# Odd-layer mixer and its closing projection: column-packed low-rank gate projection, narrower diagonal-chunk score matmuls, earlier weight splits for the next FFN

A Trainium2 kernel in Tile, reviewed for correctness before it was run.

## The reference

~~~python
import math
import jax
import jax.numpy as jnp
from jax import lax
import numpy as np
D_MODEL = 1024
BATCH = 1
SEQ = 256
DEPTH = 2
CTX_LEN = 256
GRID_W = 64
N_EVEN = (DEPTH + 1) // 2
N_ODD = DEPTH // 2
ALPHA = (2.0 * DEPTH) ** 0.25
BETA = (8.0 * DEPTH) ** -0.25
N_MOD = 9
D_FF = 2816
LN_EPS = 1e-6
D_FOURIER = D_MODEL // 2
FOURIER_GROUPS = 8
D_HYENA = D_MODEL // 2
HY_ORDER = 2
HY_SHORT = 3
HY_EMB = 33
HY_HID = 64
HY_FAST_DECAY = 0.3
HY_SLOW_DECAY = 1.5
HY_TARGET = 1e-2
EV_IN = D_FOURIER + (HY_ORDER + 1) * D_HYENA
CHUNK = 64
GLA_HEADS = 4
GLA_DK = D_MODEL // 16
GLA_DV = D_MODEL // 8
GLA_RANK = 16
GLA_TAU = 16.0
D_GLA = GLA_HEADS * GLA_DV
HG_HEADS = 4
HG_D = 128
D_HG = HG_HEADS * HG_D
OD_SIZES = (GLA_HEADS * GLA_DK, GLA_HEADS * GLA_DK, D_GLA, D_GLA, GLA_RANK, GLA_RANK,
            D_HG, D_HG, D_HG, D_HG, D_HG)
OD_IN = sum(OD_SIZES)
kernel_name = 'hybrid_fourier_hyena_gla_hgrn2_prefix_dit'
def _split(p, sizes):
    idx = np.cumsum(np.array(sizes))[:-1].tolist()
    return jnp.split(p, idx, axis=-1)
def _ln(x):
    xf = x.astype(jnp.float32)
    mu = jnp.mean(xf, axis=-1, keepdims=True)
    var = jnp.mean(jnp.square(xf - mu), axis=-1, keepdims=True)
    return (xf - mu) * lax.rsqrt(var + LN_EPS)
def _modulate(x, shift, scale):
    return (_ln(x) * (1.0 + scale) + shift).astype(x.dtype)
def _post_ln(x, y, g, b):
    z = ALPHA * x.astype(jnp.float32) + y.astype(jnp.float32)
    return (_ln(z) * g + b).astype(x.dtype)
def _rms_heads(o, g):
    of = o.astype(jnp.float32)
    return of * lax.rsqrt(jnp.mean(jnp.square(of), axis=-1, keepdims=True) + LN_EPS) * g
def _ffn_sublayer(x, shift, scale, gate, w_in, w_out, g, b):
    a, u = jnp.split(_modulate(x, shift, scale) @ w_in, 2, axis=-1)
    y = (jax.nn.silu(a) * u) @ w_out
    return _post_ln(x, 0.5 * gate * y, g, b)
def _fourier_mix(a):
    B, L, C = a.shape
    ag = a.astype(jnp.float32).reshape(B, L, FOURIER_GROUPS, C // FOURIER_GROUPS)
    y = jnp.fft.fft2(ag, axes=(1, 3), norm='ortho').real
    return y.reshape(B, L, C).astype(a.dtype)
def _short_conv(u, w, b):
    up = jnp.pad(u, ((0, 0), (1, 1), (0, 0)))
    return up[:, :-2] * w[0] + up[:, 1:-1] * w[1] + up[:, 2:] * w[2] + b
def _hyena_filters(L, w1, b1, w2, b2, w3, freq):
    f32 = jnp.float32
    t = jnp.linspace(0.0, 1.0, L, dtype=f32)[:, None]
    bands = (HY_EMB - 1) // 2
    fr = jnp.linspace(1e-4, bands - 1, bands, dtype=f32)[None, :]
    idx = jnp.arange(L, dtype=f32)[:, None]
    w = 2.0 * math.pi * idx * fr / L
    z = jnp.concatenate([t, jnp.cos(w), -jnp.sin(w)], axis=-1)
    hdn = jnp.sin(freq * (z @ w1 + b1))
    hdn = jnp.sin(freq * (hdn @ w2 + b2))
    h = (hdn @ w3).astype(f32).reshape(L, 2, HY_ORDER, D_HYENA)
    deltas = jnp.abs(jnp.linspace(math.log(HY_TARGET) / HY_SLOW_DECAY,
                                  math.log(HY_TARGET) / HY_FAST_DECAY, D_HYENA, dtype=f32))
    h = h * jnp.exp(-t * deltas)[:, None, None, :]
    fwd, bwd = h[:, 0], h[:, 1]
    k = jnp.concatenate([fwd, jnp.zeros((1, HY_ORDER, D_HYENA), f32), jnp.flip(bwd[1:], axis=0)], axis=0)
    return k / (jnp.sum(jnp.abs(k), axis=0, keepdims=True) + 1e-6)
def _fft_conv(z, k):
    L = z.shape[1]
    Z = jnp.fft.rfft(z, n=2 * L, axis=1)
    K = jnp.fft.rfft(k, n=2 * L, axis=0)
    return jnp.fft.irfft(Z * K[None], n=2 * L, axis=1)[:, :L]
def _hyena(u, conv_w, conv_b, w1, b1, w2, b2, w3, freq, skip):
    L = u.shape[1]
    u = _short_conv(u, conv_w, conv_b)
    v, x1, x2 = jnp.split(u, 3, axis=-1)
    k = _hyena_filters(L, w1, b1, w2, b2, w3, freq)
    z = v.astype(jnp.float32)
    z = x1 * (_fft_conv(z, k[:, 0]) + z * skip[0])
    z = x2 * (_fft_conv(z, k[:, 1]) + z * skip[1])
    return z.astype(u.dtype)
def _even_mixer(h, w_in, w_out, conv_w, conv_b, w1, b1, w2, b2, w3, freq, skip):
    p = h @ w_in
    a, u = p[..., :D_FOURIER], p[..., D_FOURIER:]
    y = jnp.concatenate([_fourier_mix(a), _hyena(u, conv_w, conv_b, w1, b1, w2, b2, w3, freq, skip)], axis=-1)
    return y @ w_out
def _chunked_gla(q, k, v, g, s0):
    dt = v.dtype
    B, L, H, dk = q.shape
    dv = v.shape[-1]
    n = L // CHUNK
    blk = lambda a: a.astype(jnp.float32).reshape(B, n, CHUNK, H, a.shape[-1])
    q, k, v, g = blk(q), blk(k), blk(v), blk(g)
    G = jnp.cumsum(g, axis=2)
    G_last = G[:, :, -1:]
    q_in = q * jnp.exp(G)
    k_in = k * jnp.exp(-G)
    k_out = k * jnp.exp(G_last - G)
    att = jnp.einsum('bnihd,bnjhd->bnhij', q_in, k_in)
    upto_self = jnp.tril(jnp.ones((CHUNK, CHUNK), dtype=bool))
    att = jnp.where(upto_self, att, 0.0)
    o_intra = jnp.einsum('bnhij,bnjhv->bnihv', att, v)
    def step(S, inp):
        qc, kc, vc, dc = inp
        o = jnp.einsum('bihd,bhdv->bihv', qc, S)
        S = dc[..., None] * S + jnp.einsum('bjhd,bjhv->bhdv', kc, vc)
        return S, o
    xs = (jnp.moveaxis(q_in, 1, 0), jnp.moveaxis(k_out, 1, 0), jnp.moveaxis(v, 1, 0),
          jnp.moveaxis(jnp.exp(G_last[:, :, 0]), 1, 0))
    S, o_inter = lax.scan(step, s0.astype(jnp.float32), xs)
    o = o_intra + jnp.moveaxis(o_inter, 0, 1)
    return o.reshape(B, L, H, dv).astype(dt), S
def _final_state(k, v, g):
    G = jnp.cumsum(g.astype(jnp.float32), axis=1)
    w = jnp.exp(G[:, -1:] - G)
    return jnp.einsum('blhd,blhv->bhdv', k.astype(jnp.float32) * w, v.astype(jnp.float32))
def _flip(a):
    return jnp.flip(a, axis=1)
def _scan_two_way(lat, ctx, need_ctx_out):
    q, kf, gf, kb, gb, v = lat
    cq, ckf, cgf, ckb, cgb, cv = ctx
    B, _, H, dk = kf.shape
    dv = v.shape[-1]
    if need_ctx_out:
        s0 = jnp.zeros((B, H, dk, dv), jnp.float32)
        co_f, sf = _chunked_gla(cq, ckf, cv, cgf, s0)
        co_b, sb = _chunked_gla(_flip(cq), _flip(ckb), _flip(cv), _flip(cgb), s0)
        co = co_f + _flip(co_b)
    else:
        sf = _final_state(ckf, cv, cgf)
        sb = _final_state(_flip(ckb), _flip(cv), _flip(cgb))
        co = None
    o_f, _ = _chunked_gla(q, kf, v, gf, sf)
    o_b, _ = _chunked_gla(_flip(q), _flip(kb), _flip(v), _flip(gb), sb)
    return o_f + _flip(o_b), co
def _odd_mixer(h, hc, w_in, w_out, a_up, a_b, gla_g, lb, hg_g, need_ctx_out):
    B, L, _ = h.shape
    rows = L // GRID_W
    def to_col(a):
        return a.reshape((B, rows, GRID_W) + a.shape[2:]).swapaxes(1, 2).reshape(a.shape)
    def from_col(a):
        return a.reshape((B, GRID_W, rows) + a.shape[2:]).swapaxes(1, 2).reshape(a.shape)
    def features(u):
        lead = u.shape[:2]
        heads = lambda a, H: a.reshape(lead + (H, -1))
        qc, kc, vc, rc, af, ab, qd, ffl, fbl, idd, gd = _split(u @ w_in, OD_SIZES)
        q = heads(qc, GLA_HEADS) * (GLA_DK ** -0.5)
        k = heads(kc, GLA_HEADS)
        v = heads(vc, GLA_HEADS)
        gf = heads(jax.nn.log_sigmoid((af @ a_up[0] + a_b[0]).astype(jnp.float32)) / GLA_TAU, GLA_HEADS)
        gb = heads(jax.nn.log_sigmoid((ab @ a_up[1] + a_b[1]).astype(jnp.float32)) / GLA_TAU, GLA_HEADS)
        ff = lb + (1.0 - lb) * jax.nn.sigmoid(ffl.astype(jnp.float32))
        fb = lb + (1.0 - lb) * jax.nn.sigmoid(fbl.astype(jnp.float32))
        gla = (q, k, gf, k, gb, v)
        hg = (heads(qd, HG_HEADS), heads(1.0 - ff, HG_HEADS), heads(jnp.log(ff), HG_HEADS),
              heads(1.0 - fb, HG_HEADS), heads(jnp.log(fb), HG_HEADS), heads(idd, HG_HEADS))
        return gla, hg, heads(rc, GLA_HEADS), heads(gd, HG_HEADS)
    lat_gla, lat_hg, r, g = features(h)
    ctx_gla, ctx_hg, rc, gc = features(hc)
    o_gla, co_gla = _scan_two_way(lat_gla, ctx_gla, need_ctx_out)
    o_hg, co_hg = _scan_two_way(tuple(to_col(a) for a in lat_hg), ctx_hg, need_ctx_out)
    o_hg = from_col(o_hg)
    def readout(og, oh, r_, g_):
        yg = _rms_heads(og, gla_g) * jax.nn.silu(r_.astype(jnp.float32))
        yh = _rms_heads(oh.astype(jnp.float32) * jax.nn.sigmoid(g_.astype(jnp.float32)), hg_g)
        y = jnp.concatenate([yg.reshape(og.shape[:2] + (D_GLA,)), yh.reshape(oh.shape[:2] + (D_HG,))], axis=-1)
        return y.astype(h.dtype) @ w_out
    y = readout(o_gla, o_hg, r, g)
    yc = readout(co_gla, co_hg, rc, gc) if need_ctx_out else None
    return y, yc
def setup_inputs(seed: int = 0) -> dict:
    key = jax.random.key(seed)
    ks = iter(jax.random.split(key, 28))
    D = D_MODEL
    def nrm(shape, scale):
        return jax.random.normal(next(ks), shape, jnp.float32) * scale
    return {
        'x': nrm((BATCH, SEQ, D), 1.0),
        'c': nrm((BATCH, D), 1.0),
        'ctx': nrm((BATCH, CTX_LEN, D), 1.0),
        'c_ctx': nrm((D,), 1.0),
        'mod_w': nrm((DEPTH, D, N_MOD * D), D ** -0.5),
        'mod_b': nrm((DEPTH, N_MOD * D), 0.02),
        'ffn_w_in': nrm((DEPTH, 2, D, 2 * D_FF), D ** -0.5),
        'ffn_w_out': nrm((DEPTH, 2, D_FF, D), D_FF ** -0.5 * BETA),
        'ln_g': 1.0 + nrm((DEPTH, 3, D), 0.02),
        'ln_b': nrm((DEPTH, 3, D), 0.02),
        'ev_w_in': nrm((N_EVEN, D, EV_IN), D ** -0.5),
        'ev_w_out': nrm((N_EVEN, D_FOURIER + D_HYENA, D), (D_FOURIER + D_HYENA) ** -0.5 * BETA),
        'hy_conv_w': nrm((N_EVEN, HY_SHORT, 3 * D_HYENA), HY_SHORT ** -0.5),
        'hy_conv_b': nrm((N_EVEN, 3 * D_HYENA), 0.02),
        'hy_w1': nrm((N_EVEN, HY_EMB, HY_HID), HY_EMB ** -0.5),
        'hy_b1': nrm((N_EVEN, HY_HID), 0.02),
        'hy_w2': nrm((N_EVEN, HY_HID, HY_HID), HY_HID ** -0.5),
        'hy_b2': nrm((N_EVEN, HY_HID), 0.02),
        'hy_w3': nrm((N_EVEN, HY_HID, 2 * HY_ORDER * D_HYENA), HY_HID ** -0.5),
        'hy_freq': 1.0 + nrm((N_EVEN, HY_HID), 0.02),
        'hy_skip': nrm((N_EVEN, HY_ORDER, D_HYENA), 1.0),
        'od_w_in': nrm((N_ODD, D, OD_IN), D ** -0.5),
        'od_w_out': nrm((N_ODD, D_GLA + D_HG, D), (D_GLA + D_HG) ** -0.5 * BETA),
        'gla_a_up': nrm((N_ODD, 2, GLA_RANK, GLA_HEADS * GLA_DK), GLA_RANK ** -0.5),
        'gla_a_b': nrm((N_ODD, 2, GLA_HEADS * GLA_DK), 0.02),
        'gla_norm_g': 1.0 + nrm((N_ODD, GLA_DV), 0.02),
        'hg_lb': nrm((DEPTH, D_HG), 0.1),
        'hg_norm_g': 1.0 + nrm((N_ODD, HG_D), 0.02),
    }
def reference(x, c, ctx, c_ctx, mod_w, mod_b, ffn_w_in, ffn_w_out, ln_g, ln_b,
              ev_w_in, ev_w_out, hy_conv_w, hy_conv_b, hy_w1, hy_b1, hy_w2, hy_b2, hy_w3, hy_freq, hy_skip,
              od_w_in, od_w_out, gla_a_up, gla_a_b, gla_norm_g, hg_lb, hg_norm_g):
    B = x.shape[0]
    sm = jax.nn.softmax(hg_lb.astype(jnp.float32), axis=0)
    lower_bounds = jnp.cumsum(sm, axis=0) - sm[0]
    xc = ctx
    for i in range(DEPTH):
        last = i == DEPTH - 1
        odd = i % 2 == 1
        ctx_used = odd or not last
        j = i // 2
        m = (jax.nn.silu(c) @ mod_w[i] + mod_b[i]).reshape(B, N_MOD, 1, D_MODEL)
        mc = (jax.nn.silu(c_ctx) @ mod_w[i] + mod_b[i]).reshape(N_MOD, D_MODEL)
        x = _ffn_sublayer(x, m[:, 0], m[:, 1], m[:, 2], ffn_w_in[i, 0], ffn_w_out[i, 0], ln_g[i, 0], ln_b[i, 0])
        if ctx_used:
            xc = _ffn_sublayer(xc, mc[0], mc[1], mc[2], ffn_w_in[i, 0], ffn_w_out[i, 0], ln_g[i, 0], ln_b[i, 0])
        h = _modulate(x, m[:, 3], m[:, 4])
        if odd:
            hc = _modulate(xc, mc[3], mc[4])
            y, yc = _odd_mixer(h, hc, od_w_in[j], od_w_out[j], gla_a_up[j], gla_a_b[j], gla_norm_g[j],
                               lower_bounds[i], hg_norm_g[j], not last)
        else:
            ev = (ev_w_in[j], ev_w_out[j], hy_conv_w[j], hy_conv_b[j], hy_w1[j], hy_b1[j],
                  hy_w2[j], hy_b2[j], hy_w3[j], hy_freq[j], hy_skip[j])
            y = _even_mixer(h, *ev)
            yc = _even_mixer(_modulate(xc, mc[3], mc[4]), *ev) if not last else None
        x = _post_ln(x, m[:, 5] * y, ln_g[i, 1], ln_b[i, 1])
        x = _ffn_sublayer(x, m[:, 6], m[:, 7], m[:, 8], ffn_w_in[i, 1], ffn_w_out[i, 1], ln_g[i, 2], ln_b[i, 2])
        if not last:
            xc = _post_ln(xc, mc[5] * yc, ln_g[i, 1], ln_b[i, 1])
            xc = _ffn_sublayer(xc, mc[6], mc[7], mc[8], ffn_w_in[i, 1], ffn_w_out[i, 1], ln_g[i, 2], ln_b[i, 2])
    return x
_drawn_inputs = setup_inputs
def setup_inputs(seed=0):
    import zlib
    import numpy as np
    out = dict(_drawn_inputs(seed))
    spreads = {}
    factors = {'ctx': 2.955,
     'hy_conv_b': 6.292,
     'hy_b1': 8.0,
     'hy_b2': 8.0,
     'hy_freq': 8.0,
     'gla_a_b': 8.0,
     'gla_norm_g': 8.0,
     'hg_lb': 5.137,
     'hg_norm_g': 8.0}
    for name, (base, spread) in spreads.items():
        noise = np.random.default_rng([zlib.crc32(name.encode()), seed]).standard_normal(out[name].shape)
        drawn = base * np.exp(spread * noise) if base else spread * noise
        out[name] = jnp.asarray(drawn.astype(out[name].dtype))
    for name, factor in factors.items():
        out[name] = (out[name] * factor).astype(out[name].dtype)
    return out
~~~

## The kernel before

This version passed the check below.

Parts that the change does not touch are left out, as marked.

~~~python
from contextlib import ExitStack
import numpy as np
import concourse.bass as bass
import concourse.tile as tile
from concourse import mybir
from concourse._compat import with_exitstack
F32 = mybir.dt.float32
F32R = mybir.dt.float32r
BF16 = mybir.dt.bfloat16
I32 = mybir.dt.int32
AF = mybir.ActivationFunctionType
ALU = mybir.AluOpType
PSUM = bass.MemoryType.PSUM
DRAM = bass.MemoryType.DRAM
P = 128
D = 1024
KD = D // P
L = 256
NT = 4
T = 512
FF = 2816
KF = FF // P
ALPHA = 4.0 ** 0.25
EPS = 1e-6
MAGIC = 12582912.0
TWO_PI = 2.0 * np.pi
# ... lines 27 to 29 left out
PI_F = float(np.nextafter(np.float32(np.pi), np.float32(0)))
GATE_ROW = {(0, 2): 0, (0, 5): 1, (0, 8): 2, (1, 2): 3, (1, 5): 4, (1, 8): 5}
COL_OF = {0: 0, 1: 1, 3: 2, 4: 3, 6: 4, 7: 5}
class Stream:
    def __init__(self, nc, pool, tag, bufs, spare, ahead_load, ahead_split):
# ... lines 35 to 38 left out
        self.ahead_load, self.ahead_split = ahead_load, ahead_split
    def add(self, src, split=True, spare=False, pool=False):
        self.units.append((src, split, spare, pool))
    def load_to(self, i):
        while self.n_load <= min(i, len(self.units) - 1):
# ... lines 44 to 47 left out
            else:
                w = self.pool.tile([P, 1024], F32, tag=self.tag, name=f"{self.tag}{j}", bufs=self.bufs)
# ... lines 50 to 52 left out
    def split_to(self, i):
        while self.n_split <= min(i, len(self.units) - 1):
# ... lines 55 to 57 left out
            if split:
# ... lines 59 to 61 left out
                else:
                    hi = self.pool.tile([P, 1024], F32R, tag="whi", name=f"whi{j}")
                    lo = self.pool.tile([P, 1024], F32R, tag="wlo", name=f"wlo{j}")
# ... lines 65 to 67 left out
            self.n_split += 1
    def split_spare(self, i):
        while self.n_split <= i and self.n_split < len(self.units) and self.units[self.n_split][2]:
            self.split_to(self.n_split)
    def get(self, limit=1 << 30):
        i = self.pos
        self.split_to(max(i, min(i + self.ahead_split, limit - 1)))
# ... lines 75 to 78 left out
G = {}
SEEN = {}
# ... lines 81 to 84 left out
class Flags:
    def get(self, n, d):
        return g_("F" + n, int(FL0.get(n, d)))
FL = Flags()
ORDER = """
X M M h R h X M F F M M h M m M p0 M h R p0 M p0 X h W h p1 m p1 p0 f p1 X f f F m M m f M M f m M p1 M M f p0 p1 m m w m m f m R m m t00 w f R t00 F x x p2 p3 t10 t10 c f x p2 p3 x m p2 p2 m f m p3 t20 m m p2 f t20 f f x m p3 M w c x m m f t30 t30 f w m f f m m p3 m t01 t01 x x t31 t11 t21 x t11 t21 x t31 w x x d0 d0 f x x d2 R f x d1 d2 d2 R w x d1 d0 d3 d1
"""
EVEN = """
# ... lines 93 to 96 left out
def kernel_body(ctx: ExitStack, tc: tile.TileContext, a, out, stop=None):
    nc = tc.nc
    pe, act, dve, gp, sy = nc.tensor, nc.scalar, nc.vector, nc.gpsimd, nc.sync
    cp = ctx.enter_context(tc.tile_pool(name="cp", bufs=1))
    wp = ctx.enter_context(tc.tile_pool(name="wp", bufs=3))
    sp = ctx.enter_context(tc.tile_pool(name="sp", bufs=31))
    hp = ctx.enter_context(tc.tile_pool(name="hp", bufs=1))
    tp = ctx.enter_context(tc.tile_pool(name="tp", bufs=4))
    ps = ctx.enter_context(tc.tile_pool(name="ps", bufs=8, space=PSUM))
    dp = ctx.enter_context(tc.tile_pool(name="dp", bufs=1, space=DRAM))
    ctx.enter_context(tc.manual_schedule())
    count = [0]
    def S(shape, dt=F32, name="s"):
        count[0] += 1
        return sp.tile(shape, dt, tag="s", name=f"{name}{count[0]}")
    def H(shape, dt=F32, name="h"):
        count[0] += 1
        return tp.tile(shape, dt, tag="h", name=f"{name}{count[0]}", bufs=5)
    def Q(shape, name="q", dt=F32):
        count[0] += 1
        return tp.tile(shape, dt, tag="q", name=f"{name}{count[0]}", bufs=24)
    def PS(name="ps"):
        count[0] += 1
        return ps.tile([P, 512], F32, tag="ps", name=f"{name}{count[0]}")
# ... lines 121 to 163 left out
    ident = cp.tile([P, P], F32, name="ident")
    sel = cp.tile([P, 2, 4], F32, name="sel")
    modb = cp.tile([P, 2, 9, 2, 8], F32, name="modb")
    ones = cp.tile([P, P], F32, name="ones")
    mhalf = cp.tile([P, 1], F32, name="mhalf")
    modc = cp.tile([P, 2, 6, 2, 8], F32, name="modc")
    cst = cp.tile([P, 8, 32], F32, name="cst")
    cc = cp.tile([P, 8, 2], F32, name="cc")
    gate_d = dp.tile([6, 2, D], F32, name="gate_d")
    kf_d = dp.tile([2, 2, P, 2, 512], F32, name="kf_d")
# ... lines 174 to 219 left out
    X = {}
# ... lines 221 to 327 left out
    def new_hT():
        t = hp.tile([P, KD, 2, T], F32R, tag="hT", name=f"hT{count[0]}")
# ... lines 330 to 377 left out
    def mm3(o, wh, wl, xh, xl, start, stop):
        pe.matmul(o, lhsT=wh, rhs=xh, start=start, stop=False)
        pe.matmul(o, lhsT=wh, rhs=xl, start=False, stop=False)
        pe.matmul(o, lhsT=wl, rhs=xh, start=False, stop=stop)
    def fm_unit(o, view=lambda x: x):
        hi, lo = ws.get()
        for k in range(KD):
            mm3(o, hi[:, P * k:P * k + P], lo[:, P * k:P * k + P], view(hT[k][:, 0, :]), view(hT[k][:, 1, :]), k == 0, k == KD - 1)
    def tok_mm(y, w, lhs, k, t, nk):
        hh, hl = lhs(k, t)
        for h in range(2):
            c = slice(512 * h, 512 * h + 512)
            mm3(y[h], hh, hl, w[0][:, c], w[1][:, c], k == 0, k == nk - 1)
    def tok_out(lhs, nk, tiles, fill=None, tail=0, done=None, cuts=None, hmajor=False):
        cols = {t: [slice(0, 512), slice(512, 1024)] for t in tiles}
        if cuts:
# ... lines 394 to 423 left out
    def tm_mm(y, w, kp, t):
        for kk in range(2):
# ... lines 426 to 428 left out
            mm3(y, x[:, 0], x[:, 1], w[0][:, c], w[1][:, c], k == 0, k == KD - 1)
    def tm_head(tiles, done, n=1):
        w = {}
        todo = None
# ... lines 433 to 474 left out
    TAIL = 6
# ... lines 476 to 484 left out
    def ffn(l, i, extra=(), head=None):
        hs = [{0: S([P, 2, 2, L], F32R, name="hh")} for s in range(2)]
        def done(t, y):
            h = H([P, 256], name="ht")
            act.activation(h, y[:, 0:256], AF.Silu)
# ... lines 490 to 514 left out
    def ffn_close(l, i, hs, nxt):
        ln = []
        loads = load_ln(ln, l, 2 * i, GATE_ROW[l, 8 if i else 2])
        def lhs(k, t):
            h = hs[t // 2][k // 2][:, k % 2]
            c = slice(P * (t % 2), P * (t % 2) + P)
            return h[:, 0, c], h[:, 1, c]
        def fill(k):
            if k % 2:
                hs[0].pop(k // 2)
# ... lines 525 to 534 left out
        bg.append(alternate(closing(0, y[0]), closing(1, y[1])))
        def done(t, y):
            if t == 3:
                hs.clear()
# ... lines 539 to 542 left out
            now.append(t)
        def fill(k):
            if now:
                step(g_(f"{k0}s3", 1))
# ... lines 547 to 556 left out
    cw = cp.tile([P, 12, 4], F32, name="cw")
# ... lines 558 to 602 left out
    def spectrum(o, hd, w3, win, cs, skip, T=None):
# ... lines 604 to 683 left out
        for c, e in todo:
# ... lines 685 to 696 left out
            yield
    def combine(o, c, kk):
        d = H([P, 512], name="kd")
        gp.tensor_tensor(d, *((kk[:, 1], kk[:, 0]) if c else (kk[:, 0], kk[:, 1])), op=ALU.subtract)
# ... lines 701 to 719 left out
    def even_mixer():
# ... lines 721 to 846 left out
        def over_channels():
            M = 129
            for f in range(4):
                if f % 2 == 0:
                    yr.append(S([P, 2, T], name="yr"))
                pa = PS("py")[:, 0:2 * M + 2].rearrange("p (s t) -> p s t", s=2)
                pb = PS("py")[:, 0:2 * P].rearrange("p (s t) -> p s t", s=2)
                q, m = pq.pop(f), con["four_f"]
                mm3(pa, m[:, 0, 0, 0], m[:, 0, 1, 0], q[:, 0, :, 0:M + 1], q[:, 1, :, 0:M + 1], True, True)
                mm3(pb, m[:, 0, 0, 1], m[:, 0, 1, 1], q[:, 0, :, P:], q[:, 1, :, P:], True, True)
                yield
                y = yr[f // 2][:, f % 2].rearrange("p (s t) -> p s t", s=2)
                act.copy(y[:, :, 0:M], pa[:, :, 0:M])
                dve.tensor_tensor(y[:, :, :128:-1], y[:, :, 1:128], pb[:, :, 1:], op=ALU.subtract)
                dve.tensor_tensor(y[:, :, 1:128], y[:, :, 1:128], pb[:, :, 1:], op=ALU.add)
                yield
        def fourier():
            for f in range(4):
                split(hT[f][:, 0], hT[f][:, 1], yr[f // 2][:, f % 2], gp if g_(f"fp{f}", 1) else dve)
                yield
        def to_yt(s):
            for g in range(2):
                pt = PS("pt")
                for f in range(2):
                    for e in range(2):
                        pe.transpose(pt[:, 256 * f + P * e:256 * f + P * e + P],
                                     z2[s][:, e, P * (2 * g + f):P * (2 * g + f) + P], ident)
                yield
                y = hT["all"][:, 4 + 2 * g:6 + 2 * g, :, L * s:L * s + L]
                y = y.rearrange("p k c (i e) -> p k c e i", e=2)
                split(y[:, :, 0], y[:, :, 1], pt.rearrange("p (f e i) -> p f e i", f=2, e=2))
                yield
        def renew():
            hT.clear()
            new_hT()
            yield
# ... lines 883 to 897 left out
                yield
        before, after = EVEN.split("|")
        run(go(before.split()))
        return go(after.split())
    lbc = cp.tile([P, 4, 2], F32, name="lbc")
    lbb = cp.tile([P, 2, 4], F32, name="lbb")
    def lower_bound():
        b = lbb
        mx = Q([P, 4], name="mx")
        dve.tensor_tensor(mx, b[:, 0], b[:, 1], op=ALU.max)
        e = Q([P, 2, 4], name="le")
        for i in range(2):
            dve.tensor_tensor(e[:, i], b[:, i], mx, op=ALU.subtract)
        act.activation(e, e, AF.Exp)
        sm = Q([P, 4], name="sm")
        dve.tensor_tensor(sm, e[:, 0], e[:, 1], op=ALU.add)
        dve.reciprocal(sm, sm)
        for i in range(2):
            dve.tensor_tensor(e[:, i], e[:, i], sm, op=ALU.mult)
        lb = Q([P, 4], name="lbv")
        dve.tensor_tensor(lb, e[:, 0], e[:, 1], op=ALU.add)
        dve.tensor_tensor(lb, lb, e[:, 0], op=ALU.subtract)
        dve.tensor_scalar(lbc[:, :, 1], lb, -0.5, 0.5, op0=ALU.mult, op1=ALU.add)
        dve.tensor_tensor(lbc[:, :, 0], lb, lbc[:, :, 1], op=ALU.add)
        yield
    def queue_odd():
        for f in range(17):
            ws.add(a["od_fm"][f], True, f < g_("SPN", 4), g_(f"qoi{f}", int(f in (1, 3, 4) or f > 5 and f % 2 == 1)))
        for n in range(4):
            for kp in range(4):
                ws.add(a["od_tm"][n, kp], True, n == 3, g_(f"qot{n}{kp}", kp % 2))
        for k in range(KD):
            ws.add(a["od_out"][P * k:P * k + P, :], True, k < 5, g_(f"qoo{k}", int(k < 5)))
    def odd_mixer():
        ab_c = Q([P, 2, 2], name="abc")
        sy.dma_start(out=ab_c, in_=a["gla_a_b"])
        aup = H([32, 2, 256], name="aup")
        sy.dma_start(out=aup, in_=a["gla_up"])
        reset = []
        for d in range(2):
            t = S([P, 2 * T], name="reset")
            sy.dma_start(out=t, in_=a["scan_reset"][d:d + 1, :].to_broadcast([P, 2 * T]))
            reset.append(t)
        masks = H([P, 2, P], I32, name="masks")
        sy.dma_start(out=masks, in_=a["masks"])
        def scan_view(t):
            return t.rearrange("p (w r) -> p r w", r=4)
        def raster(t):
            return t.rearrange("p (r w) -> p r w", r=4)
        F = [[None] * 3, [None] * 3]
        K = [[None] * 3, [None] * 3]
        G = [[None] * 3, [None] * 3]
        q = [None] * 3
        V = [{}, {}]
        def fm_lat(n):
            o = PS("ql")[:, 0:L]
            hi, lo = ws.get()
            for k in range(KD):
                x = hT[k][:, :, 0:L]
                mm3(o, hi[:, P * k:P * k + P], lo[:, P * k:P * k + P], x[:, 0], x[:, 1], k == 0, k == KD - 1)
            step(n)
            return o
        qs = S([P, 4, L], name="qh")
        for i in range(4):
            o = fm_lat(g_(f"o{i}", 2))
            act.copy(scan_view(qs[:, i]), raster(o))
            if i == g_("od2", 0):
                due(2)
            if i == g_("of", 3):
                flush()
        q[1], q[2] = qs[:, 0:2], qs[:, 2:4]
        q[0] = S([P, 2, L], name="qg")
        for i in range(2):
            o = fm_lat(2)
            act.activation(q[0][:, i], o, AF.Copy, scale=0.125)
            due(3)
        az = []
        for i in range(2):
            z = S([P, 2, 512], name="az")
            gp.memset(z, 0.0)
            az.append(z)
        pab = PS("pab")
        fm_unit(pab)
        ab = H([32, T], name="ab")
        act.copy(ab, pab[0:32, :])
        E, U = [], []
        def gla_exp():
            for d in range(2):
                xb = S([P, 2, T], name="xb")
                for f in range(2):
                    pg = PS("pg")
                    pe.matmul(pg, lhsT=aup[:, d, P * f:P * f + P], rhs=ab, start=True, stop=True)
                    act.activation(xb[:, f], pg, AF.Identity, bias=ab_c[:, d, f:f + 1])
                    yield
                t = F[d][0] = S([P, 2, T], name="fg")
                dve.tensor_scalar_min(t, xb, 0.0)
                dve.scalar_tensor_tensor(xb, t, 2.0, xb, op0=ALU.mult, op1=ALU.subtract)
                E.append(xb)
                yield
            for d in range(2):
                act.activation(E[d], E[d], AF.Exp)
                yield
                u = S([P, 2, T], name="gu")
                dve.tensor_scalar_add(u, E[d], 1.0)
                dve.scalar_tensor_tensor(E[d], u, 1.0, E[d], op0=ALU.subtract, op1=ALU.subtract)
                U.append(u)
                yield
                gp.tensor_tensor(F[d][0], F[d][0], E[d], op=ALU.add)
                yield
            E.clear()
        def gla_log(d):
            act.activation(U[d], U[d], AF.Ln)
# ... lines 1010 to 1030 left out
        for d in range(2):
            for i in range(4):
                j = 1 + i // 2
                pf = PS("pf")
                fm_unit(pf)
                step(g_(f"of{d}{i}", 2))
                if i % 2 == 0:
                    F[d][j] = S([P, 2, T], name="ff")
                    K[d][j] = S([P, 2, T], name="kk")
                ff, kk = F[d][j][:, i % 2], K[d][j][:, i % 2]
                act.activation(scan_view(ff[:, 0:L]), raster(pf[:, 0:L]), AF.Tanh, scale=0.5)
                act.activation(ff[:, L:], pf[:, L:], AF.Tanh, scale=0.5)
                dve.tensor_scalar(ff, ff, lbc[:, i, 1:2], lbc[:, i, 0:1], op0=ALU.mult, op1=ALU.add)
                gp.tensor_scalar(kk, ff, -1.0, 1.0, op0=ALU.mult, op1=ALU.add)
        flush()
        bg.extend([zipped(log_scan(0, j), log_scan(1, j)) for j in (1, 2)])
# ... lines 1047 to 1049 left out
        for i in range(2):
            pk = PS("pk")
            fm_unit(pk)
            step(g_(f"ok{i}", 3))
            act.copy(kg[:, i], pk)
        QK, XX, KC, DT, ST = {}, {}, {}, {}, {}
        turn = [0]
        def operands(d, j):
# ... lines 1058 to 1078 left out
            for f in range(2):
                act.activation(ec[:, f], g[:, f, L:], AF.Exp, bias=g[:, f, lc:lc + 1], scale=-1.0)
            qk = S([P, 2, 2, L], name="qk")
            dve.tensor_tensor(qk[:, 0], qt, e[:, 0], op=ALU.mult)
            dve.tensor_tensor(qk[:, 1], kl, e[:, 1], op=ALU.mult)
            yield
            xx = S([P, 2, 2, L], name="xx")
            gp.tensor_copy(chv(xx[:, 0], c0), chv(qk[:, 0], c0))
            gp.tensor_copy(chv(xx[:, 1], c1), chv(qk[:, 1], c1))
            dve.tensor_tensor(chv(xx[:, 0], c1), chv(qk[:, 0], c1), last(e[:, 0], c0).to_broadcast([P, 2, 2, 64]), op=ALU.mult)
            dve.tensor_tensor(chv(xx[:, 1], c0), chv(kl, c0), m, op=ALU.mult)
            yield
            kc = S([P, 2, 384], name="kc")
            dve.tensor_tensor(kc[:, :, 0:L], kt[:, :, L:], ec, op=ALU.mult)
            kb = kc[:, :, L:].rearrange("p f (c i) -> p f c i", c=2)
            dve.tensor_tensor(kb[:, :, c0], chv(xx[:, 1], c0)[:, :, tb], last(e[:, 0], c1)[:, :, tb].to_broadcast([P, 2, 64]), op=ALU.mult)
            dve.tensor_tensor(kb[:, :, c1], chv(kl, c1)[:, :, tb], m2, op=ALU.mult)
            dt = Q([P, 2, 1], name="dt")
            dve.tensor_tensor(dt, last(e[:, 0], c0)[:, :, tb], last(e[:, 0], c1)[:, :, tb], op=ALU.mult)
            QK[d, j], XX[d, j], KC[d, j], DT[d, j] = qk, xx, kc, dt
            G[d][j] = None
            K[d][j] = None
            yield
        def states(d, j):
# ... lines 1103 to 1105 left out
            for f in range(2):
                for tt in range(2):
                    pe.transpose(pt[:, 256 * f + P * tt:256 * f + P * tt + P], kc[:, f, P * tt:P * tt + P], ident)
                pe.transpose(pb[:, P * f:P * f + P], kc[:, f, L:], ident)
            kT = S([P, 6, P], name="kT")
            act.copy(kT[:, 0:4], pt.rearrange("p (n c) -> p n c", n=4))
            act.copy(kT[:, 4:6], pb[:, 0:256].rearrange("p (n c) -> p n c", n=2))
            yield
            yield
            yield
            pu = PS("pu")
            for f in range(2):
                for n in range(2 if j == 0 else 1):
                    r = slice(64 * n, 64 * n + 64) if j == 0 else slice(0, P)
                    hd = 2 * f + n if j == 0 else 2 * (j - 1) + f
                    vc = slice(P * hd, P * hd + P)
                    for tt in range(2):
                        pe.matmul(pu[r, P * f:P * f + P], lhsT=kT[:, 2 * f + tt, r], rhs=v[2 + tt][:, vc], start=tt == 0, stop=tt == 1)
                    pe.matmul(pu[r, 256 + P * f:256 + P * f + P], lhsT=kT[:, 4 + f, r], rhs=v[tb][:, vc], start=True, stop=True)
            st = S([P, 2, 2, P], name="st")
            act.copy(st[:, 0].rearrange("p f v -> p (f v)"), pu[:, 0:256])
            yield
            for f in range(2):
                dve.scalar_tensor_tensor(st[:, 1, f], st[:, 0, f], dt[:, f], pu[:, 256 + P * f:256 + P * f + P], op0=ALU.mult, op1=ALU.add)
            ST[d, j] = st
            KC[d, j] = None
            yield
        def attend(j, tt):
            v = V[min(j, 1)]
            lst = [(2 * h + f, f, slice(64 * h, 64 * h + 64), 2 * f + h) for h in range(2) for f in range(2)] if j == 0 else \
                [(f, f, slice(0, P), 2 * (j - 1) + f) for f in range(2)]
            nh = len(lst)
            pa = [[PS("pF") for _ in range(nh // 2)] for _ in range(2)]
            for n, f, r, hd in lst:
                for d in range(2):
                    qk, xx = QK[d, j], XX[d, j]
                    for c in (d, 1 - d):
                        kk = (qk if c == d else xx)[r, 1, f, P * tt:P * tt + P]
                        pe.matmul(pa[d][n // 2][:, P * (n % 2) + 64 * c:P * (n % 2) + 64 * c + 64], lhsT=kk,
                                  rhs=qk[r, 0, f, P * tt + 64 * c:P * tt + 64 * c + 64], start=True, stop=True)
            yield
            z = az[turn[0] % 2]
            turn[0] += 1
            for d in range(2):
                for h in range(nh // 2):
                    dve.copy_predicated(z[:, d, 256 * h:256 * h + 256].rearrange("p (n i) -> p n i", i=P),
                                        masks[:, d:d + 1, :].to_broadcast([P, 2, P]),
                                        pa[d][h][:, 0:256].rearrange("p (n i) -> p n i", i=P))
            am = H([P, 512], name="am")
            dve.tensor_tensor(am[:, 0:P * nh], z[:, 0, 0:P * nh], z[:, 1, 0:P * nh], op=ALU.add)
            yield
            yield
            po = [PS("po") for _ in range(nh // 2)]
            for n, f, r, hd in lst:
                oc = po[n // 2][:, P * (n % 2):P * (n % 2) + P]
                pe.matmul(oc, lhsT=am[:, P * n:P * n + P], rhs=v[tt][:, P * hd:P * hd + P], start=True, stop=False)
                for d in range(2):
                    s = 0 if (d == 0) == (tt == 0) else 1
                    pe.matmul(oc, lhsT=XX[d, j][r, 0, f, P * tt:P * tt + P], rhs=ST[d, j][r, s, f, :],
                              start=False, stop=d == 1)
            if j == 0:
                for h in range(2):
                    act.copy(OG[:, tt].rearrange("p (f h v) -> p h f v", f=2, h=2)[:, h],
                             po[h][:, 0:256].rearrange("p (f v) -> p f v", f=2))
            else:
                act.copy(OH[:, tt, 256 * (j - 1):256 * j], po[0][:, 0:256])
            if tt:
                for d in range(2):
                    QK[d, j] = XX[d, j] = ST[d, j] = None
            yield
        def tm_group(tiles, n):
            y = {t: PS("tm") for t in tiles}
            for kp in range(4):
                w = ws.get()
                for t in tiles:
                    tm_mm(y[t], w, kp, t)
                    step(n)
# ... lines 1183 to 1191 left out
        for t in range(2):
            act.copy(vl[:, t], y[t])
        permute(vp, vl)
        for t in range(2):
            act.copy(vc[:, t], y[2 + t])
            V[1][t], V[1][2 + t] = vp[:, t], vc[:, t]
        OG = S([P, 2, 512], name="OG")
        OH = S([P, 2, 512], name="OH")
# ... lines 1200 to 1205 left out
        for t in range(2):
            act.copy(gl_[:, t], y[t])
            act.copy(gc_[:, t], y[2 + t])
            V[0][t], V[0][2 + t] = gl_[:, t], gc_[:, t]
        gn = H([P, 2, P], name="gn")
        for n, g in enumerate(("gla_norm_g", "hg_norm_g")):
            gp.dma_start(out=gn[:, n], in_=a[g].to_broadcast([P, P]))
        def norm_heads(o, tt, gain):
# ... lines 1214 to 1221 left out
            for h in range(4):
                c = slice(P * h, P * h + P)
                dve.scalar_tensor_tensor(o[:, tt, c], o[:, tt, c], r[:, h:h + 1], gain(h), op0=ALU.mult, op1=ALU.mult)
            yield
# ... lines 1226 to 1286 left out
    def ffn_lat(l, i):
        hs = {}
        def chunk():
            y = [PS("ya"), PS("yb")]
            for kp in range(4):
                w = ws.get()
                for t in range(2):
                    tm_mm(y[t], w, kp, t)
                step(1)
            return y
        def gated(c, t, pa, pu, n):
            if t == 0:
                for f in range(0, n, 2):
                    hs[2 * c + f // 2] = S([P, 2, 2, L], F32R, name="hl")
            h = H([P, 512], name="ht")
            act.activation(h[:, 0:P * n], pa, AF.Silu)
            dve.tensor_tensor(h[:, 0:P * n], h[:, 0:P * n], pu, op=ALU.mult)
            return to_features(slice(P * t, P * t + P), [hs[2 * c + f] for f in range(n // 2)], h)
        bg.append(tm_head((0, 1), lambda t, pa, pu: gated(0, t, pa, pu, 4), 2))
        bg.append(mods([(1, 8)]))
        for c in range(1, 5):
            pa = chunk()
            pu = chunk()
            bg[0:0] = [gated(c, t, pa[t], pu[t], 4) for t in range(2)]
        p = chunk()
        bg[0:0] = [gated(5, t, p[t][:, 0:256], p[t][:, 256:512], 2) for t in range(2)]
        flush()
        def lhs(k, t):
            b = hs[k // 2][:, k % 2]
            return b[:, 0, P * t:P * t + P], b[:, 1, P * t:P * t + P]
# ... lines 1317 to 1319 left out
        def final(t, y):
            key[0] = "z"
            if t == 0:
                yield from post_ln(t, y, gates[0], g, b, 2 * ALPHA, 4 * EPS, True)
                sy.dma_start(out=out[0, 0:P, :], in_=X[t])
                return
# ... lines 1326 to 1328 left out
            for p in y:
                c = slice(c0, c0 + p.shape[-1])
                dve.tensor_tensor(z[:, c], p, gates[0][:, c], op=ALU.mult)
                yield
# ... lines 1333 to 1341 left out
            rpow(rstd, mv[:, 1:2], 4 * EPS)
            yield
            for h in range(2):
                c = slice(512 * h, 512 * h + 512)
                dve.scalar_tensor_tensor(z[:, c], z[:, c], mv[:, 0:1], g[:, c], op0=ALU.subtract, op1=ALU.mult)
            yield
            for h in range(2):
                c = slice(512 * h, 512 * h + 512)
                dve.scalar_tensor_tensor(x1[:, c], z[:, c], rstd, b[:, c], op0=ALU.mult, op1=ALU.add)
                (act if h else sy).dma_start(out=out[0, P * t:P * t + P, c], in_=x1[:, c])
                yield
        def done(t, y):
            f = final(t, y)
            if t:
                for _ in range(3):
                    next(f)
            bg.append(f)
        tok_out(lhs, KF, (0, 1), lambda k: step(2 if k < KF - TAIL else 1), TAIL, done,
                [slice(0, 512), slice(512, 768), slice(768, 1024)])
        flush()
    def mixer_close(l, tiles, nxt):
        ln = []
        run(load_ln(ln, l, 1, GATE_ROW[l, 5], tiles[-1] // 2 + 1))
        g, b, gates = ln
        def lhs(k, t):
            return hT[k][:, 0, P * t:P * t + P], hT[k][:, 1, P * t:P * t + P]
        def done(t, y):
            if t == tiles[-1]:
                ws.split_spare(ws.pos + g_(f"{k0}a", 3))
                flush()
            else:
                ws.split_spare(ws.pos + g_(f"{k0}A{t}", 0))
                older.append(t - 1)
            if t == tiles[0]:
                key[0] = k0
            bg.append(close(t, y, gates[t // 2], g, b, ALPHA, EPS, nxt, True))
        k0 = f"m{l}"
        def fill(k):
            step(g_(f"{k0}s", 2))
            if k == g_(f"{k0}k", 5) and older:
                due(older.pop())
        older = []
        tok_out(lhs, KD, tiles, fill, KD, done, None, g_(f"{k0}h", 0))
    def dump_hT():
        for k in range(KD):
            o = H([P, T], name="o")
            dve.tensor_tensor(o, hT[k][:, 0].bitcast(F32), hT[k][:, 1].bitcast(F32), op=ALU.add)
            sy.dma_start(out=out[k], in_=o)
    def dump_X():
        for t in range(NT):
            sy.dma_start(out=out[t], in_=X[t])
    sy.dma_start(out=cc, in_=a["c_cols"])
    gp.memset(cst, 0.0)
    dve.memset(mhalf, -0.5)
    dve.memset(ones, 1.0)
    act.activation(cst[:, :, 0:2], cc, AF.Silu)
    queue_ffn(0, 0)
    queue_even()
    queue_ffn(0, 1)
    queue_ffn(1, 0)
    queue_odd()
    queue_ffn_lat(1, 1)
    fo = filter_operands()
    hid = next(fo)
    act.dma_start(out=ident, in_=a["ident"])
    xT = {}
    def load_x(t):
        X[t] = S([P, D], name="x")
        sy.dma_start(out=X[t], in_=a["x"][P * t:P * t + P, :])
    def prepare(t):
# ... lines 1412 to 1414 left out
        for g in range(2):
            c = slice(512 * g, 512 * g + 512)
            if FL.get(f"xT{t}{g}", t < 2):
                dve.tensor_copy(xT[t][:, c], transposed(g, st[t]))
            else:
                act.copy(xT[t][:, c], transposed(g, st[t]))
            yield
    def first_mods():
        for h in range(2):
            for m in range(2):
                pm = PS("pm")
                for k in range(KD):
                    if k % 2 == 0:
                        w = ms.get().rearrange("p (k c) -> p k c", k=2)
                    for j in range(4):
                        pe.matmul(pm[32 * j:32 * j + 32, 0:P], lhsT=cst[:, k, :], rhs=w[:, k % 2, P * j:P * j + P],
                                  start=k == 0, stop=k == KD - 1, tile_position=(0, 32 * j))
                    if k % 2:
                        yield
                rr = H([P, P], name="modr")
                act.copy(rr, pm[:, 0:P])
                yield
                pt = PS("pt")
                pe.matmul(pt[:, 0:8], lhsT=rr, rhs=sel.rearrange("p s j -> p (s j)"), start=True, stop=True)
                dve.scalar_tensor_tensor(modc[:, 0, COL_OF[m], :, 4 * h:4 * h + 4], pt[:, 0:8].rearrange("p (s j) -> p s j", s=2),
                                         float(m), modb[:, 0, m, :, 4 * h:4 * h + 4], op0=ALU.add, op1=ALU.add)
                yield
    for h in range(2):
        for m in range(2):
            for kk in range(4):
                src = a["mod_w0"][256 * kk:256 * kk + 256, D * m + 512 * h:D * m + 512 * h + 512]
                ms.add(src.rearrange("(k p) c -> p k c", k=2), False)
    first = first_mods()
    def W(shape, name):
        count[0] += 1
        tag = {"fb": "whi", "s2": "wlo", "ab": "wlo", "kk": "whi"}[name]
        return wp.tile(shape, F32, tag=tag, name=f"{name}{count[0]}")
    act.dma_start(out=sel, in_=a["sel"])
# ... lines 1453 to 1459 left out
    def split_cs():
        for i in range(2):
            split(cs[:, i, 0], cs[:, i, 1], con["dft"][:, i], gp if FL.get(f"c{i}", 1) else dve)
            yield
    def split_w():
        for i in range(6):
            ws.split_to(i)
            yield
    wm = PS("wm")
# ... lines 1469 to 1500 left out
    go(order[:order.index("x")])
    def head(tiles, done):
        y = {}
        def units():
# ... lines 1505 to 1558 left out
def lay_out(inputs):
# ... lines 1560 to 1564 left out
    o["mod_w0"] = i["mod_w"][0][:, 0:2 * D]
    o["mod_w"] = i["mod_w"].reshape(2, D, 9, KD, P).transpose(0, 2, 3, 4, 1)
    o["c_rows"] = np.stack([i["c"][0], i["c_ctx"]])
    o["mod_bias"] = np.broadcast_to(i["mod_b"].reshape(2, 9, 1, 8, P), (2, 9, 2, 8, P)).transpose(4, 0, 1, 2, 3)
# ... lines 1569 to 1574 left out
    o["ln_g"], o["ln_b"] = i["ln_g"], i["ln_b"]
    o["ffn_in"] = i["ffn_w_in"].reshape(2, 2, KD, P, 2, KF, P).transpose(0, 1, 5, 4, 3, 2, 6).reshape(2, 2, KF, 2, P, 1024)
    o["ffn_out"] = i["ffn_w_out"]
    pairs = lambda w: w.reshape(4, 2, P, 512).transpose(0, 2, 1, 3).reshape(4, P, 1024)
    o["ev_tm"] = pairs(i["ev_w_in"][0][:, :512])
    o["ev_in"] = i["ev_w_in"][0][:, 512:].reshape(KD, P, 12, P).transpose(2, 1, 0, 3).reshape(12, P, 1024)
    o["ev_out"] = i["ev_w_out"][0]
    o["hy_conv"] = np.concatenate([i["hy_conv_w"][0], i["hy_conv_b"]], 0).reshape(4, 12, P).transpose(2, 1, 0)
# ... lines 1583 to 1599 left out
    o["dft"] = cs.transpose(1, 0, 2, 3).astype(f32)
    o["idft"] = (cs.transpose(3, 0, 2, 1) / L).astype(f32)
    ang = TWO_PI * np.outer(np.arange(64), np.arange(64)) / 64
    four = np.zeros((P, 2, P))
    for g in range(2):
        c = slice(64 * g, 64 * g + 64)
        four[c, 0, c], four[c, 1, c] = np.cos(ang), -np.sin(ang)
    o["four_f"] = four.astype(f32)[:, None]
    ang = TWO_PI * np.outer(np.arange(L), np.arange(L)) / L
    m = np.concatenate([np.cos(ang)[:, 0:129], np.sin(ang)[:, 1:128]], 1) / 128
    m = m.astype(f32).reshape(2, 64, 2, L).transpose(0, 2, 1, 3)
    o["four_t"] = m.reshape(2, P, L).transpose(1, 0, 2)[:, None]
    od = i["od_w_in"][0]
    cols = [1568 + P * n for n in range(4)] + [0, P] + [1536] + [2080 + P * n for n in range(8)] + [256, 384]
    o["od_fm"] = np.stack([od[:, c:c + P].reshape(KD, P, P).transpose(1, 0, 2).reshape(P, 1024) for c in cols])
    o["od_tm"] = np.stack([pairs(od[:, c:c + 512]) for c in (3104, 512, 3616, 1024)])
    o["od_out"] = np.concatenate([i["od_w_out"][0][512:], i["od_w_out"][0][:512]])
    w = i["ffn_w_in"]
    o["ffn_head"] = np.stack([[pairs(np.concatenate([w[l, n, :, 0:256], w[l, n, :, FF:FF + 256]], 1)) for n in range(2)] for l in range(2)])
    w = w[1, 1]
    parts = []
    for c in range(5):
        parts += [w[:, 512 * c:512 * c + 512], w[:, FF + 512 * c:FF + 512 * c + 512]]
    parts.append(np.concatenate([w[:, 2560:FF], w[:, FF + 2560:]], 1))
    o["ffn_tm"] = np.stack([pairs(m) for m in parts])
    up = np.zeros((32, 2, 256), f32)
    up[0:16, 0], up[16:32, 1] = i["gla_a_up"][0]
    o["gla_up"] = up
    o["gla_a_b"] = i["gla_a_b"][0].reshape(2, 2, P).transpose(2, 0, 1)
    o["gla_norm_g"], o["hg_norm_g"] = i["gla_norm_g"], i["hg_norm_g"]
    o["hg_lb"] = i["hg_lb"].reshape(2, 4, P).transpose(2, 0, 1)
    reset = np.ones((2, 2, T), f32)
    reset[0][:, [0, 64, 128, 192, 256]] = 0
    reset[1][:, [63, 127, 191, 255, 511]] = 0
    o["scan_reset"] = reset.reshape(2, 2 * T)
    jj, ii = np.arange(P)[:, None], np.arange(P)[None]
    o["masks"] = np.stack([jj <= ii, jj >= ii], 1).astype(np.int32)
    return {k: np.ascontiguousarray(v) for k, v in o.items()}
def build(nc, arrays, out_shape, stop=None):
    aps = {n: nc.dram_tensor(f"in_{n}_dram", v.shape, mybir.dt.from_np(v.dtype), kind="ExternalInput").ap()
           for n, v in arrays.items()}
    out = nc.dram_tensor("out_0_dram", out_shape, F32, kind="ExternalOutput").ap()
    with tile.TileContext(nc) as tc:
        kernel_body(tc, aps, out, stop)
def kernel(**inputs):
    import concourse.bacc as _bacc
    from concourse.bass_utils import run_bass_kernel_spmd as _run
    nc = _bacc.Bacc("TRN2", target_bir_lowering=False, num_devices=1)
    arrays = lay_out(inputs)
    build(nc, arrays, (1, L, D))
    r = _run(nc, [{f"in_{n}_dram": v for n, v in arrays.items()}], core_ids=[0])
    return r.results[0]["out_0_dram"]
~~~

## The change

The low-rank gate projection needs only 32 output columns. It now takes its weights unsplit in fp32, spreads the eight K-chunks over four column groups of the PE array, and lets a four-times replicated `gla_up` add the partial sums. In attention, the score matmul of a query chunk whose keys lie only in that same chunk is limited to those 64 key rows, and the GLA heads skip one pipeline pause. In the last mixer's closing projection, weights are split ahead during the first tile and the output halves are taken one after the other, so the next FFN starts sooner.

~~~diff
--- before.py
+++ after.py
@@ -921,18 +921,18 @@
         dve.tensor_tensor(lbc[:, :, 0], lb, lbc[:, :, 1], op=ALU.add)
         yield
     def queue_odd():
         for f in range(17):
-            ws.add(a["od_fm"][f], True, f < g_("SPN", 4), g_(f"qoi{f}", int(f in (1, 3, 4) or f > 5 and f % 2 == 1)))
+            ws.add(a["od_fm"][f], f != 6, f < g_("SPN", 4), g_(f"qoi{f}", int(f in (1, 3, 4) or f > 5 and f % 2 == 1)))
         for n in range(4):
             for kp in range(4):
                 ws.add(a["od_tm"][n, kp], True, n == 3, g_(f"qot{n}{kp}", kp % 2))
         for k in range(KD):
             ws.add(a["od_out"][P * k:P * k + P, :], True, k < 5, g_(f"qoo{k}", int(k < 5)))
     def odd_mixer():
         ab_c = Q([P, 2, 2], name="abc")
         sy.dma_start(out=ab_c, in_=a["gla_a_b"])
-        aup = H([32, 2, 256], name="aup")
+        aup = H([P, 2, 256], name="aup")
         sy.dma_start(out=aup, in_=a["gla_up"])
         reset = []
         for d in range(2):
             t = S([P, 2 * T], name="reset")
@@ -976,11 +976,16 @@
             z = S([P, 2, 512], name="az")
             gp.memset(z, 0.0)
             az.append(z)
         pab = PS("pab")
-        fm_unit(pab)
-        ab = H([32, T], name="ab")
-        act.copy(ab, pab[0:32, :])
+        w = ws.get()
+        for n in range(2):
+            for k in range(KD):
+                j = k % 4
+                pe.matmul(pab[32 * j:32 * j + 32, :], lhsT=w[:, P * k:P * k + 32], rhs=hT[k][:, n, :].bitcast(F32),
+                          start=n == 0 and k < 4, stop=n == 1 and k >= 4, tile_position=(0, 32 * j))
+        ab = H([P, T], name="ab")
+        act.copy(ab, pab)
         E, U = [], []
         def gla_exp():
             for d in range(2):
                 xb = S([P, 2, T], name="xb")
@@ -1139,12 +1144,14 @@
             for n, f, r, hd in lst:
                 for d in range(2):
                     qk, xx = QK[d, j], XX[d, j]
                     for c in (d, 1 - d):
-                        kk = (qk if c == d else xx)[r, 1, f, P * tt:P * tt + P]
-                        pe.matmul(pa[d][n // 2][:, P * (n % 2) + 64 * c:P * (n % 2) + 64 * c + 64], lhsT=kk,
+                        ks = slice(64 * c, 64 * c + 64) if c == d else slice(0, P)
+                        kk = (qk if c == d else xx)[r, 1, f, P * tt + ks.start:P * tt + ks.stop]
+                        pe.matmul(pa[d][n // 2][ks, P * (n % 2) + 64 * c:P * (n % 2) + 64 * c + 64], lhsT=kk,
                                   rhs=qk[r, 0, f, P * tt + 64 * c:P * tt + 64 * c + 64], start=True, stop=True)
-            yield
+            if j:
+                yield
             z = az[turn[0] % 2]
             turn[0] += 1
             for d in range(2):
                 for h in range(nh // 2):
@@ -1365,24 +1372,30 @@
         g, b, gates = ln
         def lhs(k, t):
             return hT[k][:, 0, P * t:P * t + P], hT[k][:, 1, P * t:P * t + P]
         def done(t, y):
+            seen["y"] = t
             if t == tiles[-1]:
-                ws.split_spare(ws.pos + g_(f"{k0}a", 3))
+                if not l:
+                    ws.split_spare(ws.pos + g_(f"{k0}a", 3))
                 flush()
             else:
-                ws.split_spare(ws.pos + g_(f"{k0}A{t}", 0))
+                if not l:
+                    ws.split_spare(ws.pos + g_(f"{k0}A{t}", 0))
                 older.append(t - 1)
             if t == tiles[0]:
                 key[0] = k0
             bg.append(close(t, y, gates[t // 2], g, b, ALPHA, EPS, nxt, True))
         k0 = f"m{l}"
         def fill(k):
             step(g_(f"{k0}s", 2))
+            if l and "y" not in seen:
+                ws.split_to(first + (4, 5, 7, 8, 9, 10, 11, 11)[k])
             if k == g_(f"{k0}k", 5) and older:
                 due(older.pop())
-        older = []
-        tok_out(lhs, KD, tiles, fill, KD, done, None, g_(f"{k0}h", 0))
+        older, seen = [], {}
+        first = ws.pos
+        tok_out(lhs, KD, tiles, fill, KD, done, None, l == 1)
     def dump_hT():
         for k in range(KD):
             o = H([P, T], name="o")
             dve.tensor_tensor(o, hT[k][:, 0].bitcast(F32), hT[k][:, 1].bitcast(F32), op=ALU.add)
@@ -1623,9 +1636,9 @@
     parts.append(np.concatenate([w[:, 2560:FF], w[:, FF + 2560:]], 1))
     o["ffn_tm"] = np.stack([pairs(m) for m in parts])
     up = np.zeros((32, 2, 256), f32)
     up[0:16, 0], up[16:32, 1] = i["gla_a_up"][0]
-    o["gla_up"] = up
+    o["gla_up"] = np.tile(up, (4, 1, 1))
     o["gla_a_b"] = i["gla_a_b"][0].reshape(2, 2, P).transpose(2, 0, 1)
     o["gla_norm_g"], o["hg_norm_g"] = i["gla_norm_g"], i["hg_norm_g"]
     o["hg_lb"] = i["hg_lb"].reshape(2, 4, P).transpose(2, 0, 1)
     reset = np.ones((2, 2, T), f32)
~~~

## The check

The check is the build for the chip, then a run in the instruction-level simulator with its race detector on. The run must end, and the outputs must be finite and agree with the reference within bounds. The ways it can end:

A. it passes
B. a data race: two accesses to the same memory (SBUF, PSUM or DRAM) that nothing orders, a PSUM bank conflict among them
C. a semaphore race: a wait that different increments can meet, or an increment or clear that is not ordered with a wait and can change what the wait sees
D. deadlock or hang: instructions wait on each other for ever, whether the build finds the cycle, the simulator stops, or the run times out
E. NaN or inf turns up in an output or on the way
F. wrong values: finite, but they differ from the reference by more than the check allows
G. a read of memory that was never written or still holds another tile's data, or an access out of bounds
H. the build refuses the kernel: no space, an operand or instruction that the hardware rules do not allow, or a check of the builder such as low-precision accumulation
I. the chip stops the program with an error

## The review, before the run

**Gate projection.** Unit 6 of `od_fm` is column block 1536, which holds the two rank-16 gates in its first 32 columns. It is added with `f != 6` as its split flag and taken by a single `w = ws.get()`, so the stream position still agrees.
- The `ms` stream already takes unsplit units this way.
- `w[:, P * k:P * k + 32]` selects the correct columns of chunk k.
- Group j gets four matmuls: k=j and k=j+4, each for n=0 (high part) and n=1 (low part). Only the first has start, and only the last has stop.
- The four groups share a bank but lie in different 32-partition quadrants. The Trainium skill's PSUM page says a start clears bits per bank and quadrant, so they do not disturb each other. `first_mods` uses the same interleaving.
- All 128 rows of `pab` are written before `act.copy(ab, pab)`.
- `np.tile(up, (4, 1, 1))` has shape [128, 2, 256], which matches `aup`. Contracting over 128 partitions sums the four partials exactly once.
- `bitcast(F32)` keeps the element size. Full fp32 products of w with hi and lo are no worse than the three-term form.

**Slots.** `aup` and `ab` keep 2 KiB per partition. The raw tile of unit 6 lives until its PE reads. A later load may wait for it, but those matmuls do not need that load, so no cycle shows.

**Closing projection.** `first` and `seen` are set before `tok_out` runs.
- `split_to(first + 11)` reaches the first four FFN units. With its default of 3, the old `split_spare(ws.pos + g_(f"{k0}a", 3))` would reach at most the same unit.
- Now it happens while the output weights are still live: five spare units (about 10 of the 31 `s` slots if each holds hi and lo) plus three `whi`/`wlo` pairs.
- Four more spare units would bring this to about 18 slots, plus X, gains and gates, so it should fit.
- `split_to` does not stop at a non-spare unit as `split_spare` does, so a non-spare unit among those four would want a fourth `whi` slot. The queueing code is not shown, which leaves some deadlock risk.
- For layer 0 the behaviour is unchanged.

**Attention scores: least trusted.** The mask logic is right. For d=0, c=0, keys 64–127 are masked by `jj <= ii`. For d=1, c=1, keys 0–63 are masked by `jj >= ii`. The dropped products could never reach `z`. Row tiles for h=0 and h=1 still write different banks. Output at partition 64 with M=64 already occurs in `states`.

The reader did not shrink with the writer. When `c == d`, the matmul writes only `pa[d][n // 2][ks, ...]`, which is 64 partitions. The `dve.copy_predicated` data operand is still `pa[d][h][:, 0:256]`, all 128 partitions.

- In `pa[0]`, partitions 64–127 of columns 0–63 and 128–191 have no writer.
- In `pa[1]`, partitions 0–63 of columns 64–127 and 192–255 have none.
- Before the change, both c values wrote all 128 rows, so the 256 columns were complete.

No other instruction fills those bytes. `gp.memset(z, 0.0)` clears only the destination. `start=True` clears bits, not data.

The eight `ps` slots have been recycled many times by then, so these bytes hold an earlier tile's results. The predicate keeps junk out of `z`, so the arithmetic would survive. The instruction's data operand still covers the bytes, and the simulator refuses a VectorE read of PSUM bytes that still belong to an earlier tile. Only a check that honours the predicate would let this through, and no line of the code closes the gap. Limiting the copy to the written rows, or writing the full block, would close it.

**Ordering.** Dropping the yield for j=0 only moves issue order. Tile still orders the PE writes before the VectorE reads, and `z` alternates between two buffers with unchanged masks.

Chances: A 38, B 2, C 1, D 6, E 3, F 2, G 45, H 3, I 0.

Forecast: G

## The result

The version read memory that it had not written, or went out of bounds.

~~~text
RuntimeError: Attempt to read data for psum tensor pF1509_11975 (id: 360) accessed memory that's potentially conflicting with
  - pt1502_11900 (line 120, id: 356)
~~~

## The repair

A later version passed the same check. Against the failing version:

~~~diff
--- before.py
+++ after.py
@@ -1149,21 +1149,23 @@
                         kk = (qk if c == d else xx)[r, 1, f, P * tt + ks.start:P * tt + ks.stop]
                         pe.matmul(pa[d][n // 2][ks, P * (n % 2) + 64 * c:P * (n % 2) + 64 * c + 64], lhsT=kk,
                                   rhs=qk[r, 0, f, P * tt + 64 * c:P * tt + 64 * c + 64], start=True, stop=True)
             if j:
                 yield
             z = az[turn[0] % 2]
             turn[0] += 1
             for d in range(2):
                 for h in range(nh // 2):
-                    dve.copy_predicated(z[:, d, 256 * h:256 * h + 256].rearrange("p (n i) -> p n i", i=P),
-                                        masks[:, d:d + 1, :].to_broadcast([P, 2, P]),
-                                        pa[d][h][:, 0:256].rearrange("p (n i) -> p n i", i=P))
+                    for r, n, cs in ((slice(0, P), P, 64 * (1 - d)), (slice(64 * d, 64 * d + 64), 64, 64 * d)):
+                        cs = slice(cs, cs + 64)
+                        dve.copy_predicated(z[r, d, 256 * h:256 * h + 256].rearrange("p (n i) -> p n i", i=P)[:, :, cs],
+                                            masks[r, d:d + 1, cs].to_broadcast([n, 2, 64]),
+                                            pa[d][h][r, 0:256].rearrange("p (n i) -> p n i", i=P)[:, :, cs])
             am = H([P, 512], name="am")
             dve.tensor_tensor(am[:, 0:P * nh], z[:, 0, 0:P * nh], z[:, 1, 0:P * nh], op=ALU.add)
             yield
             yield
             po = [PS("po") for _ in range(nh // 2)]
             for n, f, r, hd in lst:
                 oc = po[n // 2][:, P * (n % 2):P * (n % 2) + P]
                 pe.matmul(oc, lhsT=am[:, P * n:P * n + P], rhs=v[tt][:, P * hd:P * hd + P], start=True, stop=False)
                 for d in range(2):
~~~

## Why

**The fault.** The change shrinks a write but leaves its reader as it was. In `attend`, the score matmul now picks `ks = slice(64 * c, 64 * c + 64) if c == d else slice(0, P)` and writes `pa[d][n // 2][ks, ...]`. Before the change, both values of c wrote `pa[d][n // 2][:, ...]`, so all 128 partitions of each 64-column piece were filled.

The written rectangles in each 128-column head block are now:
- d=0, c=0: partitions 0–63, columns 0–63.
- d=0, c=1: partitions 0–127, columns 64–127.
- d=1, c=1: partitions 64–127, columns 64–127.
- d=1, c=0: partitions 0–127, columns 0–63.

One 64 by 64 corner per head block therefore has no writer. For d=0 it is partitions 64–127 of columns 0–63. For d=1 it is partitions 0–63 of columns 64–127.

The reader is `dve.copy_predicated`, with `pa[d][h][:, 0:256]` as its data operand. That covers all 128 partitions of both head blocks, missing corners included.

**How the message arises.** `pa` is allocated with `PS("pF")`, from the pool tag `ps` with eight slots that every `PS` call shares. A `pF` tile takes over a slot in which an earlier tile left results. The matmuls claim only the rectangles they write, so the corner still belongs to the earlier tile. The read is then refused: a read of `pF1509` touched bytes recorded for `pt1502`. In the code shown, `copy_predicated` is the only instruction that reads a `pF` tile.

That the masks discard the corner does not help. For d=0 the condition `jj <= ii` is false there, and for d=1 `jj >= ii` is false there. The refusal comes from what the instruction reads, not from what it stores.

**The repair.** It replaces the one wide copy with two per d and h. The tuple `(slice(0, P), P, 64 * (1 - d))` takes the columns of c = 1−d over all partitions. The tuple `(slice(64 * d, 64 * d + 64), 64, 64 * d)` takes the columns of c = d over the 64 written partitions. The operands `z[r, ...]`, `masks[r, ...]` and `pa[d][h][r, 0:256]` are cut to the same rectangles.

These are exactly the four rectangles the matmuls write, so the unwritten bytes are no longer read. This is a cure rather than a silenced check. The copies now never write the corner of `z`, and it keeps the zero of `gp.memset(z, 0.0)`, which is the value the masks left there before. The sum in `am` is the same.

**What has nothing to do with it.** The repair leaves these untouched, and the repaired version passes: the column-packed gate projection, the tiled `gla_up`, the `ws.split_to` calls in `mixer_close`, the `l == 1` argument, and `if j:` before `yield`.

**What stays open.** The message names neither the instruction nor the values of j, tt, d and h at the refused read. It does not say which generator made `pt1502`, since several use that name. How the old tile's values would have affected the output was not run.

## On a chip

Probably no harm beyond the checker's objection: the stale corner is read, but the predicate is zero there, so it should not reach `z`. This rests on the masks built in `lay_out` and on the copy storing only where its predicate is set. No chip run is shown. The Trainium skill's PSUM page says that a starting matmul clears status bits and that the bytes it does not write keep their old data, readable by VectorE.

## The review in hindsight

The review forecast G, and the cause it named is the one the run showed. The deciding step was "The reader did not shrink with the writer": it set `[ks, ...]` in the matmul against `[:, 0:256]` in the copy and listed the unwritten corners for both directions. It also named the recycled `ps` slots as the source of the old bytes, and the message confirms this by naming a `pt` tile. One of its two suggested cures, limiting the copy to the written rows, is what the repair does.

Its main flaw is the weighting. Having found that no line closes the gap, it still gave a pass 38 against 45, on the chance of "a check that honours the predicate". The code offered no support for that escape.

The passing repair also bears out the areas it called safe: the gate projection and the attention issue order without the yield for j=0. It clears the deadlock risk the review left open for the earlier weight splits.

## What to carry to other kernels

When a write is narrowed because part of its result is masked later, find every reader of that tile and compare its rectangle with the union of the writes. A predicate or mask that discards values does not make the bytes behind them legal to read; the simulator refused this read although every unwritten position was masked. In a pool whose slots rotate, an unwritten corner can hold an earlier tile's data, so either cut the reader to what is written or keep writing the full block.
